# A change to a kernel

A Trainium2 kernel in raw Bass. Each change is traced through the code before it is run; then its result is given, and at the end why.

## The inputs

From the reference program:

~~~python
D_MODEL = 1024
BATCH = 1
SEQ = 512
DEPTH = 2
DEC_BATCH = 8
DEC_SEQ = 8
PAST_LEN = 2048
PAGE_SIZE = 128
N_HEADS = 16
HEAD_DIM = D_MODEL // N_HEADS
KV_HEADS = 2
GROUP = N_HEADS // KV_HEADS
IDX_HEADS = 8
IDX_DIM = 64
TOPK_MAX = 256
WINDOW = 128
N_BUCKETS = 32
MAX_DISTANCE = 128
D_FF = 2688
RMS_EPS = 1e-6
Q_BLOCK = 128
N_A_LAYERS = (DEPTH + 1) // 2
N_B_LAYERS = DEPTH // 2
QW = N_HEADS * HEAD_DIM
KVW = KV_HEADS * HEAD_DIM
A_SPLITS = (QW, QW + KVW, QW + 2 * KVW, QW + 2 * KVW + IDX_HEADS * IDX_DIM,
            QW + 2 * KVW + IDX_HEADS * IDX_DIM + IDX_DIM)
A_IN = A_SPLITS[-1] + IDX_HEADS
B_SPLITS = (QW, QW + KVW)
B_IN = QW + 2 * KVW
NEG = float(np.finfo(np.float32).min)
kernel_name = 'hybrid_dsa_swa_macaron_step'
_drawn_inputs = setup_inputs
def setup_inputs(seed: int = 0) -> dict:
    key = jax.random.key(seed)
    ks = jax.random.split(key, 18)
    n_pages = PAST_LEN // PAGE_SIZE
    n_pool = (5 * DEC_BATCH * n_pages) // 4
    def nrm(k, shape, scale=1.0):
        return jax.random.normal(k, shape, jnp.float32) * scale
    page_table = jax.random.permutation(ks[5], n_pool)[:DEC_BATCH * n_pages].reshape(DEC_BATCH, n_pages).astype(jnp.int32)
    return {
        'x_prompt': nrm(ks[0], (BATCH, SEQ, D_MODEL)),
        'x_sample': nrm(ks[1], (DEC_BATCH, DEC_SEQ, D_MODEL)),
        'cache_kv': nrm(ks[2], (N_A_LAYERS, n_pool, PAGE_SIZE, 2, KV_HEADS, HEAD_DIM)),
        'cache_idx': nrm(ks[3], (N_A_LAYERS, n_pool, PAGE_SIZE, IDX_DIM)),
        'state_win_kv': nrm(ks[4], (N_B_LAYERS, DEC_BATCH, WINDOW, 2, KV_HEADS, HEAD_DIM)),
        'page_table': page_table,
        'rel_bias': nrm(ks[6], (N_BUCKETS, N_HEADS), 0.5),
        'ffn_norm': 1.0 + nrm(ks[7], (DEPTH, 2, D_MODEL), 0.1),
        'ffn_w_gate': nrm(ks[8], (DEPTH, 2, D_MODEL, D_FF), D_MODEL ** -0.5),
        'ffn_w_up': nrm(ks[9], (DEPTH, 2, D_MODEL, D_FF), D_MODEL ** -0.5),
        'ffn_w_down': nrm(ks[10], (DEPTH, 2, D_FF, D_MODEL), D_FF ** -0.5),
        'mix_norm': 1.0 + nrm(ks[11], (DEPTH, D_MODEL), 0.1),
        'a_w_in': nrm(ks[12], (N_A_LAYERS, D_MODEL, A_IN), D_MODEL ** -0.5),
        'a_w_out': nrm(ks[13], (N_A_LAYERS, QW, D_MODEL), QW ** -0.5),
        'b_w_in': nrm(ks[14], (N_B_LAYERS, D_MODEL, B_IN), D_MODEL ** -0.5),
        'b_w_out': nrm(ks[15], (N_B_LAYERS, QW, D_MODEL), QW ** -0.5),
        'b_sinks': nrm(ks[16], (N_B_LAYERS, N_HEADS)),
        'final_norm': 1.0 + nrm(ks[17], (D_MODEL,), 0.1),
    }
def setup_inputs(seed=0):
    import zlib
    import numpy as np
    out = dict(_drawn_inputs(seed))
    spreads = {}
    factors = {'b_sinks': 5.248}
    for name, (base, spread) in spreads.items():
        noise = np.random.default_rng([zlib.crc32(name.encode()), seed]).standard_normal(out[name].shape)
        drawn = base * np.exp(spread * noise) if base else spread * noise
        out[name] = jnp.asarray(drawn.astype(out[name].dtype))
    for name, factor in factors.items():
        out[name] = (out[name] * factor).astype(out[name].dtype)
    return out
~~~

## The kernel

This version passes the check below. Parts that the changes do not touch are left out, as marked.

~~~python
import math
from contextlib import ExitStack
import concourse.bass as bass
import numpy as np
from concourse import mybir
F32 = mybir.dt.float32
F32R = mybir.dt.float32r
BF16 = mybir.dt.bfloat16
ALU = mybir.AluOpType
ACT = mybir.ActivationFunctionType
AX = mybir.AxisListType.X
P = 128
D = 1024
ND = D // P
SEQ = 512
NQT = SEQ // P
NB, NT = 8, 8
# ... lines 18 to 23 stand in the diff
HEADS, HD, KVH = 16, 64, 2
GRP = HEADS // KVH
IH, IDIM = 8, 64
PAST, PAGE = 2048, 128
NPG = PAST // PAGE
NPOOL = 5 * NB * NPG // 4
KEYS = PAST + NT
NEAR = P + NT
TOPK_P = min(256, SEQ // 4)
# ... lines 33 to 38 left out
NBUCK, MAXD = 32, 128
# ... lines 40 to 42 left out
SEGK = PAST // HALVES
SEGW = SEGK + NT
RING = 3
DB = NF // RING
GU_CHUNKS, DN_CHUNKS = 2 * NF, ND * RING
A_CHUNKS, B_CHUNKS = 1 + IH // 2 + 2 + GRP, 2 + GRP
def layout():
    at, chunk, acc, event = {}, 0, 0, 1
    for name, chunks, accs, events in (
# ... lines 52 to 54 left out
        at[name] = (chunk, acc, event)
        chunk, acc, event = chunk + chunks, acc + accs, event + events
    return at
class Steps:
    def __init__(self, eng, sem):
        self.eng, self.sem, self.n, self.i, self.per = eng, sem, 0, None, 0
    def mark(self, ins):
        ins.then_inc(self.sem, 1)
        self.n += 1
    def settle(self):
        self.eng.wait_ge(self.sem, self.n if self.i is None else self.i * self.per + self.n)
    def done(self, ins):
        self.mark(ins)
        self.settle()
    def loop(self, i, per):
        self.i, self.per, self.first = i, per, self.n
    def end(self, times):
        assert self.n == self.first + self.per
        self.n, self.i = self.first + self.per * times, None
def mixer_memory(sb, L):
    m = {}
    def mb(c, name, shape, dt=F32):
        m[name] = sb(c, name + L, shape, dt)
    with ExitStack() as c:
        mb(c, "kT", [P, TOK])
        mb(c, "kvtok", [P, NTT, 2 * KVW])
        if L == "A":
            with ExitStack() as c2:
                mb(c2, "rS", [P, 2, SEQ])
# ... lines 84 to 100 left out
        if L == "A":
            with ExitStack() as c2:
                mb(c2, "pmask", [P, NQT - 1, SEQ], BF16)
                mb(c2, "scs", [P, SEGW])
                mb(c2, "scw", [P, SEGW])
                mb(c2, "kiw", [P, NTT, IDIM + IH])
                mb(c2, "wis", [P, NQT, IH])
                mb(c2, "scp1", [P, 2 * P])
                mb(c2, "cmask", [P, P])
                mb(c2, "rep", [P, P])
                mb(c2, "tailm", [P, NT])
            with ExitStack() as c2:
                mb(c2, "kv2", [P, NPG, 2 * KVW])
            mb(c, "kv2room", [P, NPG * 2 * KVW])
            with ExitStack() as c2:
                mb(c2, "kic", [P, NB, NPG // 2, PAGE])
            with ExitStack() as c2:
                mb(c2, "kv0", [P, NPG, 2 * KVW])
                mb(c2, "kv1", [P, NPG, 2 * KVW])
            with ExitStack() as c2:
                mb(c2, "kv0room", [P, NPG * 2 * KVW])
                mb(c2, "p", [P, 2, KVH, SEQ])
                mb(c2, "pt", [P, KVH, NQT, P])
                mb(c2, "otok", [P, GRP, KVH, HD])
            mb(c, "kvroom", [P, 2 * NPG * 2 * KVW])
            with ExitStack() as c2:
                mb(c2, "pairm", [P, NB, NS])
            mb(c, "maskS", [P, SEGW], BF16)
            mb(c, "lists", [P, HALVES, TOPK_S])
            mb(c, "cut", [P, 8])
            mb(c, "selb", [P, NB, P], BF16)
            with ExitStack() as c2:
# ... lines 133 to 145 stand in the diff
                    mb(c3, "qiT", [P, IH // 2, TOK])
                    mb(c3, "qiS", [P, NB, 2, NS])
            with ExitStack() as c2:
                mb(c2, "KT", [P, PAST])
                mb(c2, "ps", [P, KEYS])
                mb(c2, "pts", [P, NPG + 1, P])
                mb(c2, "os", [P, P])
        else:
            mb(c, "kv", [P, NB, 2 * KVW])
# ... lines 155 to 157 left out
            mb(c, "qT", [P, GRP, TOK])
            mb(c, "strip", [P, KVH, GRP, 2 * P])
            mb(c, "vT", [P, TOK])
            mb(c, "p", [P, 2, KVH, SEQ])
# ... lines 162 to 166 left out
            mb(c, "ptsn", [NT, NB, P])
            mb(c, "os", [P, NB, P])
    return m
def bass_hybrid_step(nc, io):
    at = layout()
    ctx = ExitStack()
    with ctx:
        def sb(c, name, shape, dt=F32):
            return c.enter_context(nc.sbuf_tensor(name, shape, dt))
# ... lines 176 to 183 stand in the diff
        ssum = sb(ctx, "ssum", [P, TOK])
        sq = sb(ctx, "sq", [P, TOK])
        ident = sb(ctx, "ident", [P, P])
        identb = sb(ctx, "identb", [P, P], BF16)
# ... lines 188 to 196 stand in the diff
            xtok = sb(c, "xtok", [P, NTT, D])
            grows = sb(c, "grows", [7 * ND, P])
            tabx = sb(c, "tabx", [NBUCK + 1, HEADS])
            coef = sb(c, "coef", [NBUCK + 1, GW])
            gvec = sb(c, "gvec", [HEADS, GW])
        mixers = {L: mixer_memory(sb, L) for L in "AB"}
        psum = ctx.enter_context(nc.psum_tensor("psum", [P, 8, SEQ], F32))
        bank = [psum[:, k, :] for k in range(8)]
        PS = [psum[:, 2 * k:2 * k + 2, :] for k in range(4)]
        sample_logits = psum[:, 0:4, :].rearrange("p k c -> p (k c)")
# ... lines 207 to 211 left out
        acc_evac = sem("acc_evac")
# ... lines 213 to 233 left out
        MS = {L: {k: sem(k + L) for k in both + only[L]} for L in "AB"}
# ... lines 235 to 237 left out
            n = dict(ffn=GU_CHUNKS + DN_CHUNKS, inA=A_CHUNKS, inB=B_CHUNKS, out=ND)
            return used(at[name][0] + n[name if name in n else name[:3]] - 1)
        def gh_base(name):
            return NF * int(name[3]) + 1
        norm_of = {0: 0, 1: 4, 2: 1, 3: 2, 4: 5, 5: 3}
        STAT = PS[3]
        def halves(ap):
            return ap.rearrange("p (h t) -> p h t", h=2)
# ... lines 246 to 252 stand in the diff
            def chunk(n, i, per, parts):
                s = n % RING
                sp.wait_ge(w_split, n + 1 + per * i)
                for dst, src in parts(WST[s]):
                    sp.dma_start(dst, src).then_inc(stage_in[s], 16)
            def cols(w, c0, width=P):
                v = w.rearrange("(b p) n -> p b n", p=P)
                def parts(st):
                    d = st[:, 0:ND * width].rearrange("p (b c) -> p b c", b=ND)
                    return [(d[h * 64:h * 64 + 64], v[h * 64:h * 64 + 64, :, bass.ds(c0, width)]) for h in range(2)]
# ... lines 263 to 269 left out
            def ffn(name, l, s):
                n0 = at[name][0]
                wg, wu, wd = io["ffn_w_gate"][l, s], io["ffn_w_up"][l, s], io["ffn_w_down"][l, s]
                with sp.Fori(0, NF // RING) as i:
# ... lines 274 to 278 left out
                with sp.Fori(0, ND) as i:
                    for q in range(RING):
                        def parts(st):
                            d = st[:, 0:DB * P].rearrange("p (b c) -> p b c", b=DB)
# ... lines 283 to 287 left out
            def project_out(name, w, first, last):
                n0 = at[name][0]
                v = w.rearrange("(n g d) m -> n d g m", n=KVH, d=HD)
                for t in range(first, last):
# ... lines 292 to 299 left out
            def gather_keys(b):
                for j, page in enumerate(pages_of(b)):
# ... lines 302 to 304 left out
            def gather_last_keys(i):
# ... lines 306 to 309 left out
                for j, page in enumerate(pages):
# ... lines 311 to 325 left out
            def kv_pages(b):
# ... lines 327 to 336 left out
                for j, page in enumerate(pages_of(b)):
# ... lines 338 to 340 left out
            for dst, src in ((grows[0:4 * ND, :], io["ffn_norm"].rearrange(
# ... lines 342 to 344 left out
                sp.dma_start(dst, src).then_inc(const_in, 16)
# ... lines 346 to 352 left out
            for c, parts in enumerate(todo):
# ... lines 354 to 366 left out
            for c, parts in enumerate(todo):
# ... lines 368 to 371 left out
        def _(pool):
            pool.memset(warm[:, 0:1], 0.0).then_inc(w_split, RING)
            pool.memset(warm[:, 1:2], 0.0).then_inc(w_used, RING)
            pool.memset(warm[:, 2:3], 0.0).then_inc(acc_evac, RING)
            pool.memset(warm[:, 3:4], 0.0).then_inc(gh_ready, 1)
            pool.dma_start(identb[:, :], io["c_ident"]).then_inc(identb_in, 16)
            def split(n, i, per, width):
# ... lines 379 to 384 left out
                nc.gpsimd.tensor_copy(WSP[s][:, 0, 0:width], WST[s][:, 0:width]).then_inc(w_hi, 1)
                pool.wait_ge(w_hi, n + 1 + k)
                nc.gpsimd.tensor_tensor(WSP[s][:, 1, 0:width], WST[s][:, 0:width],
                                        WSP[s][:, 0, 0:width].bitcast(F32), ALU.subtract).then_inc(w_split, 1)
            def ffn(name):
                n0 = at[name][0]
                with pool.Fori(0, NF // RING) as i:
                    for j in range(2 * RING):
                        split(n0 + j, i, 2 * RING, ND * P)
                with pool.Fori(0, ND) as i:
                    for q in range(RING):
                        split(n0 + GU_CHUNKS + q, i, RING, DB * P)
            ffn("ffn0")
            for c in range(A_CHUNKS):
                split(at["inA"][0] + c, None, 0, ND * (IDIM + IH) if c == 0 else ND * P)
# ... lines 400 to 403 left out
            for dst, src in ((slice(0, NS), slice(NS, P)), (slice(NS, P), slice(0, NS))):
                pool.dma_start(lists[dst, 1, :], lists[src, 0, :]).then_inc(MS["A"]["lists_in"], 16)
            for t in range(ND):
                split(at["outA"][0] + t, None, 0, ND * P)
            ffn("ffn1")
            ffn("ffn2")
            for c in range(B_CHUNKS):
                split(at["inB"][0] + c, None, 0, ND * P)
            for t in range(ND):
                split(at["outB"][0] + t, None, 0, ND * P)
            ffn("ffn3")
# ... lines 415 to 427 stand in the diff
                    ins = mm(STAT[:, h, 0:HALF], ones[:, :], sq[:, h * HALF:(h + 1) * HALF], start=d == 0,
                             stop=d == ND - 1)
                return ins
            def statistics(e):
                if e == 0:
                    square_sums(ND - 1).then_inc(stat_done, 1)
                    return
                pe.wait_ge(sq_used, 8 * e + 8)
                for h in range(2):
                    ins = mm(STAT[:, h, 0:HALF], ones[:, :], ssum[:, h * HALF:(h + 1) * HALF], start=True, stop=True)
                ins.then_inc(stat_done, 1)
            def project(n, a, i, per, width, fresh=None):
                k = 0 if i is None else per * i
                pe.wait_ge(w_split, n + 1 + RING + k)
                pe.wait_ge(acc_evac, a + 1 + k)
                if fresh is not None:
                    pe.wait_ge(x_upd, 8 * fresh - 1)
# ... lines 445 to 451 stand in the diff
                for j in range(2 * RING):
                    project(n0 + j, a0 + j, None, 0, P, e if j == 0 else None)
                    if j == 0:
                        statistics(e - 1)
                with pe.Fori(1, NF // RING) as i:
                    for j in range(2 * RING):
                        project(n0 + j, a0 + j, i, 2 * RING, P)
                aend = a0 + GU_CHUNKS
                pe.wait_ge(acc_evac, aend - 1 + RING)
                with pe.Fori(0, ND // 2) as i:
                    for j in range(2):
                        pe.wait_ge(x_upd, 8 * e + j - 1 + 2 * i)
                        for q in range(RING):
                            n = n0 + GU_CHUNKS + j * RING + q
# ... lines 466 to 472 stand in the diff
                n0, _, e = at[name]
                for t in range(ND):
                    n = n0 + t
                    if t > 1:
# ... lines 477 to 483 stand in the diff
            def mixer_new_rows(m, ms, a, first_bank):
                pe.wait_ge(acc_evac, a + RING)
                for t in range(NTT):
                    w = min(P, TOK - t * P)
                    if t > 1:
                        pe.wait_ge(ms["kvt_sb"], t - 1)
                    bk = bank[6 + t % 2]
                    nc.tensor.transpose(bk[0:w, 0:P], m["kT"][:, t * P:t * P + w], ident[:, :])
                    nc.tensor.transpose(bk[0:w, P:2 * P], m["vT"][:, t * P:t * P + w], ident[:, :])\
                        .then_inc(ms["kvt_ps"], 1)
                for h in range(2):
                    pe.wait_ge(ms["kvt_sb"], NTT - 1 + h)
                    bk = bank[6 + (NTT + h) % 2]
                    for k in range(NB // 2):
                        b = h * NB // 2 + k
                        ins = nc.tensor.transpose(bk[0:NT, k * P:(k + 1) * P],
                                                  m["vT"][:, SEQ + b * NT:SEQ + (b + 1) * NT], ident[:, :])
                    ins.then_inc(ms["vnew_ps"], 1)
            def prompt_attention(L, m, ms, aend):
                units = [(i, g) for i in range(NQT) for g in range(GRP)]
                pe.wait_ge(acc_evac, aend + RING)
                pe.wait_ge(ms["kvt_sb"], NTT)
                pe.wait_ge(ms["vnew_sb"], 2)
                def logits(u):
                    i, g = units[u]
                    k0, nk = key_range(L, i)
                    if u > 1:
                        pe.wait_ge(ms["p_set"], 2 * (u - 1))
                    masked = L == "A" and i > 0
                    if masked:
                        pe.wait_ge(ms["pmask_set"], i)
                        pe.wait_ge(identb_in, 16)
                        for n in range(KVH):
                            mm(PS[u % 2][:, n, 0:nk], identb[:, :], m["pmask"][:, i - 1, 0:nk], start=True, stop=False)
                    for n in range(KVH):
                        h = slice(n * HD, (n + 1) * HD)
                        ins = mm(PS[u % 2][:, n, 0:nk], m["qT"][h, g, i * P:(i + 1) * P], m["kT"][h, k0:k0 + nk],
# ... lines 521 to 524 left out
                for u, (i, g) in enumerate(units):
                    k0, nk = key_range(L, i)
# ... lines 527 to 538 left out
                    for n in range(KVH):
# ... lines 540 to 542 left out
                        for k in range(nk // P):
                            ins = mm(bank[6 + n][:, g * HD:(g + 1) * HD], m["pt"][:, n, k, :],
# ... lines 545 to 555 left out
            def paged_sample_attention(m, ms):
                LG = sample_logits
# ... lines 558 to 561 left out
                def keys(b, c):
# ... lines 563 to 569 left out
                    for k, j in enumerate(pages):
# ... lines 571 to 573 left out
                def logits(b, c):
# ... lines 575 to 577 left out
                    q, k0 = m["qbd"][:, b, :], c * SEQ
                    h, s0 = slice(k0 // SEGK * NS, (k0 // SEGK + 1) * NS), k0 % SEGK
                    mm(LG[:, k0:k0 + SEQ], m["selb"][h, b, :], m["maskS"][h, s0:s0 + SEQ], start=True, stop=False)
                    ins = mm(LG[:, k0:k0 + SEQ], q, m["KT"][:, k0:k0 + SEQ], start=False, stop=True)
                    ins.then_inc(ms["qkS_ps"], 1)
                def new_logits():
                    for b in range(NB):
                        at_ = slice(b * NT, (b + 1) * NT)
                        mm(bank[7][:, at_], m["selb"][NS:P, b, :], m["maskS"][NS:P, SEGK:SEGW], start=True, stop=False)
                        ins = mm(bank[7][:, at_], m["qbd"][:, b, :], m["kT"][:, SEQ + b * NT:SEQ + (b + 1) * NT],
                                 start=False, stop=True)
                    ins.then_inc(ms["newS_ps"], 1)
                def weights_transposed(b, k):
# ... lines 591 to 594 left out
                    for c, j in enumerate(PT_TILES[k]):
# ... lines 596 to 680 left out
            def key_weights(m, ms, a0):
                pe.wait_ge(acc_evac, a0 + 2 + 1 + RING)
# ... lines 683 to 692 left out
            def indexer(m, ms, a0):
                def prompt_dots(v):
                    i, c = 1 + v // 4, v % 4
                    if v < 2:
                        pe.wait_ge(acc_evac, a0 + 3 + v + 1 + RING)
# ... lines 698 to 745 left out
            mm(bank[7][0:HEADS, 0:GW], tabx[:, :], coef[:, :], start=True, stop=True).then_inc(g_ps, 1)
# ... lines 747 to 790 left out
            aend = a0 + A_CHUNKS
# ... lines 792 to 806 left out
            aend = a0 + B_CHUNKS
# ... lines 808 to 825 left out
        def _(act):
            fn = nc.scalar.activation
            steps = Steps(act, act_step)
            def update(e, layer=None):
                def high(d):
                    fn(XH[:, d, :], X[:, d, :], ACT.Copy, scale=gain(norm_of[e], d)).then_inc(xh_done, 1)
                def square(d):
                    if e or d:
                        act.wait_ge(sq_used, 8 * e + d)
                    fn(sq[:, :], X[:, d, :], ACT.Square).then_inc(sq_done, 1)
# ... lines 836 to 846 left out
            def root(e):
                act.wait_ge(var_done, e + 1)
                fn(rstd[:, :], rstd[:, :], ACT.Sqrt).then_inc(sd_done, 1)
            def ffn(name):
                n0, a0, e = at[name]
                root(e - 1)
                with act.Fori(0, NF // RING) as i:
                    for j in range(RING):
                        act.wait_ge(acc_evac, RING + a0 + 2 * j + 1 + 2 * RING * i)
# ... lines 856 to 902 left out
            def paged_sample_attention(m, ms):
# ... lines 904 to 910 left out
                def exps(b):
                    act.wait_ge(ms["nmS_set"], b + 1)
                    for c in range(PARTS):
# ... lines 914 to 916 left out
                        src = sample_logits[:, at_] if c < KT_GROUPS else m["newS"][:, b, :]
# ... lines 918 to 939 left out
            for t in range(NTT):
                src = io["x_prompt"][0, t * P:(t + 1) * P, :] if t < NQT else \
                    io["x_sample"].rearrange("b t d -> (b t) d")
                act.dma_start(xtok[0:src.shape[0], t, :], src).then_inc(x_in, 16)
# ... lines 944 to 959 left out
            for name, key in (("pairm", "c_pairm"), ("cmask", "c_cmask"), ("rep", "c_rep"), ("tailm", "c_tailm")):
                dst = m[name]
                dst = dst.rearrange("p a b -> p (a b)") if name == "pairm" else dst[:, :]
                act.dma_start(dst, io[key]).then_inc(ms["mix_in"], 16)
# ... lines 964 to 982 left out
            for kind, k in INDEX_ORDER:
                if kind == "prompt":
# ... lines 985 to 988 left out
                    fn(m["rP"][:, k % 2, :, 0:w], PS[k % 2][:, :, 0:w], ACT.Relu, scale=IDIM ** -0.5)\
                        .then_inc(ms["rP_set"], 1)
                else:
# ... lines 992 to 994 left out
                    fn(m["rS"][:, k % 2, :], bank[6 + k % 2][:, :], ACT.Relu, scale=IDIM ** -0.5)\
                        .then_inc(ms["rS_set"], 1)
            hi = slice(IDIM, 2 * IDIM)
            act.wait_ge(ms["dotsS_ps"], SAMPLE_DOTS + 1)
            act.wait_ge(ms["r_usedS"], SAMPLE_DOTS - 1)
            fn(m["rS"][hi, 0, 0:NS], bank[7][hi, 0:NS], ACT.Relu, scale=IDIM ** -0.5).then_inc(ms["rS_set"], 1)
# ... lines 1001 to 1023 left out
            sinks, last = io["b_sinks"][0], io["rel_bias"][NBUCK - 1]
            for dst, src in ((m["wm"][:, :], io["c_wmask"]), (m["wmS"][:, :], io["c_wmaskS"])):
                act.dma_start(dst, src).then_inc(ms["mix_in"], 16)
            with nc.allow_non_contiguous_dma(reason="16 numbers, spread over the rows of the heads"):
                for row, wide, tall in ((sinks, m["nsink"], m["nsinkS"][:, :]), (last, m["es"], m["esS"][:, 0:1])):
# ... lines 1029 to 1047 left out
            for t in range(NTT):
                w = min(P, TOK - t * P)
                for h in range(2):
                    k = 2 * t + h
                    act.wait_ge(fin_ps, k + 1)
                    fn(xtok[0:w, t, h * SEQ:(h + 1) * SEQ], PS[k % 3][0:w, 0, :], ACT.Copy).then_inc(fin_sb, 1)
                act.wait_ge(fin_sb, 2 * t + 2)
                dst = io["y_prompt"][0, t * P:(t + 1) * P, :] if t < NQT else \
                    io["y_sample"].rearrange("b t d -> (b t) d")
                act.dma_start(dst, xtok[0:w, t, :]).then_inc(y_out, 16)
            act.wait_ge(y_out, 16 * NTT)
        @block.vector
        def _(dve):
            tt, stt, ts = nc.vector.tensor_tensor, nc.vector.scalar_tensor_tensor, nc.vector.tensor_scalar
            steps = Steps(dve, dve_step)
            def low(e, d):
                dve.wait_ge(xh_done, 8 * e + d + 1)
                stt(XL[:, d, :], X[:, d, :], gain(norm_of[e], d), XH[:, d, :].bitcast(F32), ALU.mult, ALU.subtract)\
                    .then_inc(xl_done, 1)
            def load_x():
                for d in range(ND):
                    dve.wait_ge(xt_done, d + 1)
                    nc.vector.tensor_copy(X[:, d, 0:SEQ], PS[d % RING][:, 0, :])
                    nc.vector.tensor_copy(X[:, d, SEQ:TOK], PS[d % RING][:, 1, 0:NS]).then_inc(x_upd, 1)
# ... lines 1072 to 1077 stand in the diff
                    if d == 0:
                        nc.vector.tensor_copy(ssum[:, :], sq[:, :]).then_inc(sq_used, 1)
                    else:
                        dve.wait_ge(sq_used, 8 * e + d)
                        tt(ssum[:, :], ssum[:, :], sq[:, :], ALU.add).then_inc(sq_used, 1)
                for d in range(ND):
                    if deferred and d == ND - 1:
# ... lines 1085 to 1091 stand in the diff
                    if e in norm_of and (not deferred or d == ND - 1):
                        low(e, d)
                    add_squares(d)
            def rms(e):
                dve.wait_ge(stat_done, e + 1)
                if e == 0:
                    dve.sem_inc(sq_used, 1)
                ts(halves(rstd[:, :]), STAT[:, :, 0:HALF], 1.0 / D, EPS, ALU.mult, ALU.add).then_inc(var_done, 1)
                dve.wait_ge(sd_done, e + 1)
                nc.vector.reciprocal(rstd[:, :], rstd[:, :]).then_inc(rstd_done, 1)
                dve.wait_ge(rstd_done, e + 1)
            def ffn(name):
# ... lines 1104 to 1119 stand in the diff
                        f = bass.ds(i * RING + j, 1)
                        steps.done(nc.vector.tensor_copy(GH[:, f, :].rearrange("p a t -> p (a t)"), us[:, :]))
                        tt(GL[:, f, :].rearrange("p a t -> p (a t)"), us[:, :],
                           GH[:, f, :].rearrange("p a t -> p (a t)").bitcast(F32), ALU.subtract).then_inc(gh_ready, 1)
                steps.end(NF // RING)
                dve.wait_ge(gh_ready, gh_base(name) + NF)
# ... lines 1126 to 1137 stand in the diff
                dve.wait_ge(acc_evac, aend + RING)
                for n in range(KVH):
                    h = slice(n * HD, (n + 1) * HD)
                    dst = m["qbd"][h].rearrange("p b (n g t) -> p n g b t", n=KVH, g=GRP)[:, n]
                    ins = nc.vector.tensor_copy(dst, m["qT"][h, :, SEQ:TOK].rearrange("p g (b t) -> p g b t", b=NB))
                ins.then_inc(ms["qbd_set"], 1)
            def prompt_attention(L, m, ms, between, after):
                units = [(i, g) for i in range(NQT) for g in range(GRP)]
                def finish(i):
                    dve.wait_ge(ms["p_set"], 2 * GRP * (i + 1))
                    rs, ri = m["rs"][:, i], m["ri"][:, i]
                    if L == "B":
                        dve.wait_ge(ms["es_set"], i + 1)
                        steps.done(tt(rs, rs, m["es"][:, :, :], ALU.add))
                    steps.done(nc.vector.reciprocal(ri, rs))
                    dve.wait_ge(ms["pv_ps"], 2 * GRP * (i + 1))
                    for n in range(KVH):
                        tt(m["otok"][:, :, n, :], bank[6 + n].rearrange("p (g d) -> p g d", g=GRP),
                           m["ri"][:, i, n, :].unsqueeze(2).to_broadcast([P, GRP, HD]), ALU.mult)\
                            .then_inc(ms["o_evac"], 1)
                    for h in range(2):
                        dve.wait_ge(ms["ot_ps"], 2 * i + h + 1)
                        s = (slice(0, P), slice(4 * h, 4 * h + 4), slice(i * P, (i + 1) * P))
                        src = bank[4 + h].rearrange("p (g t) -> p g t", g=4)
                        steps.done(nc.vector.tensor_copy(XH[s], src))
                        tt(XL[s], src, XH[s].bitcast(F32), ALU.subtract).then_inc(ms["ot_evac"], 1)
                for u, (i, g) in enumerate(units):
                    if g == 0:
                        between(i)
                    k0, nk = key_range(L, i)
                    w = min(nk, 2 * P)
                    dve.wait_ge(ms["qk_ps"], u + 1)
                    near = PS[u % 2][:, :, nk - w:nk]
                    steps.done(tt(near, near, m["strip"][:, :, g, 2 * P - w:2 * P], ALU.add))
                    nm = m["nm"][:, i, :, g]
                    ins = nc.vector.tensor_reduce(nm, PS[u % 2][:, :, 0:nk], AX, ALU.max, negate=True)
                    if L == "B":
                        steps.done(ins)
                        ins = tt(nm, nm, m["nsink"][:, :, g], ALU.min)
                    ins.then_inc(ms["nm_set"], 1)
                    if L == "B" and g == GRP - 1:
# ... lines 1179 to 1181 left out
                        tt(m["es"][:, :, :], m["nm"][:, i], m["nsink"][:, :, :], ALU.subtract).then_inc(ms["es_in"], 1)
# ... lines 1183 to 1186 left out
            def paged_sample_attention(m, ms):
                LG = sample_logits
                def maxima(b, c):
                    dve.wait_ge(ms["qkS_ps"], KT_GROUPS * b + c + 1)
                    part = LG[:, c * SEQ:(c + 1) * SEQ]
                    if c == KT_GROUPS - 1:
                        near = part[:, SEQ - P:SEQ]
                        steps.done(tt(near, near, m["biasS"][:, 0:P], ALU.add))
                    steps.mark(nc.vector.tensor_reduce(m["nmP"][:, b, c:c + 1], part, AX, ALU.max, negate=True))
                    if c == KT_GROUPS - 1:
                        steps.settle()
# ... lines 1198 to 1209 left out
                def outputs(b):
                    dve.wait_ge(ms["otS_ps"], b + 1)
                    part = []
                    for n in range(KVH):
                        h = slice(n * HD, (n + 1) * HD)
                        c = OT_AT.start + n * HD
                        part.append((bank[7][h, c:c + HD].rearrange("p (g t) -> p g t", g=GRP),
                                     (h, slice(0, GRP), slice(SEQ + b * NT, SEQ + (b + 1) * NT))))
                    for src, s in part:
                        steps.mark(nc.vector.tensor_copy(XH[s], src))
                    steps.settle()
                    for src, s in part:
                        ins = tt(XL[s], src, XH[s].bitcast(F32), ALU.subtract)
                    ins.then_inc(ms["otS_evac"], 1)
                dve.wait_ge(ms["newS_ps"], 1)
                tt(m["newS"][:, :, :], bank[7][:, 0:NB * NT].rearrange("p (b t) -> p b t", b=NB),
                   m["biasS"][:, P:NEAR].unsqueeze(1).to_broadcast([P, NB, NT]), ALU.add).then_inc(ms["newS_set"], 1)
                dve.wait_ge(ms["newS_set"], 1)
                steps.mark(nc.vector.tensor_reduce(m["nmP"][:, :, PARTS - 1], m["newS"][:, :, :], AX, ALU.max,
# ... lines 1229 to 1231 left out
                for b in range(NB):
# ... lines 1233 to 1240 left out
                    steps.done(nc.vector.tensor_reduce(m["rsS"][:, b:b + 1], m["rsP"][:, b, :], AX, ALU.add))
                    steps.done(nc.vector.reciprocal(ri, m["rsS"][:, b:b + 1]))
                    dve.wait_ge(ms["pvS_ps"], b + 1)
                    ts(m["os"][:, :], bank[7][:, PV_AT], ri, None, ALU.mult).then_inc(ms["osS_set"], 1)
                outputs(NB - 1)
            def window_sample_attention(m, ms):
                for k, group in enumerate(LOGIT_GROUPS):
# ... lines 1248 to 1253 left out
                    tt(nm, nm, m["nsinkS"][:, :].to_broadcast([P, n]), ALU.min).then_inc(ms["nmS_set"], 1)
# ... lines 1255 to 1264 left out
                for half in range(2):
                    dve.wait_ge(ms["pvS_ps"], half + 1)
                    of = slice(half * HALF_B, (half + 1) * HALF_B)
                    tt(m["os"][:, of, :], bank[(4, 0)[half]].rearrange("p (b d) -> p b d", b=HALF_B),
                       m["riS"][:, of].unsqueeze(2).to_broadcast([P, HALF_B, P]), ALU.mult).then_inc(ms["osS_set"], 1)
                for half in range(2):
                    dve.wait_ge(ms["otS_ps"], half + 1)
                    part = []
                    for n in range(KVH):
                        h = slice(n * HD, (n + 1) * HD)
                        src = bank[1 + half][h, :].rearrange("p (b c) -> p b c", b=HALF_B)[:, :, n * HD:(n + 1) * HD]
                        t0 = SEQ + half * HALF_B * NT
                        high, low = (Z[h, 0:GRP, t0:t0 + HALF_B * NT].rearrange("p g (b t) -> p g b t", b=HALF_B)
# ... lines 1278 to 1300 left out
            for c in range(IH // 2):
                project(n0 + 1 + c, a0 + 1 + c, [(both, m["qiT"][:, c, :], 1.0)])
                dve.wait_ge(acc_evac, a0 + 1 + c + 1 + RING)
                for src in range(2):
                    h = 2 * c + src
                    for dst in range(2):
                        s, d = slice(src * 64, src * 64 + 64), slice(dst * 64, dst * 64 + 64)
                        ins = nc.vector.tensor_copy(m["qiS"][d, :, dst, h * NT:(h + 1) * NT],
                                                    m["qiT"][s, c, SEQ:TOK].rearrange("p (b t) -> p b t", b=NB))
# ... lines 1310 to 1312 left out
            for half, at_ in ((lo, slice(0, NS)), (hi, slice(NS, P))):
                ins = tt(m["wbl"][half, :, at_], bank[5][half, 0:NS].unsqueeze(1).to_broadcast([NS, NB, NS]),
                         m["pairm"][half, :, :], ALU.mult)
            ins.then_inc(ms["wbl_set"], 1)
            dve.wait_ge(ms["kiw_sb"], 1)
            steps.mark(ts(m["wis"][:, :, :], m["kiw"][:, 0:NQT, IDIM:IDIM + IH], IH ** -0.5, None, ALU.mult))
            scs = m["scs"]
            steps.mark(nc.vector.memset(scs[0:NS, SEGK:SEGW], TAKEN))
            steps.mark(nc.vector.memset(m["cut"][0:NS, 0:1], 0.0))
            steps.mark(nc.vector.memset(m["cut"][NS:P, 0:1], 1.0))
            steps.settle()
            scp = {1: m["scp1"][:, 0:2 * P], 2: sq[:, 0:3 * P], 3: ssum[:, 0:4 * P]}
            def add_scores(v):
                i, c = 1 + v // 4, v % 4
                dve.wait_ge(ms["rP_set"], v + 1)
                for e in range(2):
                    h = 2 * c + e
                    r, w = m["rP"][:, v % 2, e, 0:(i + 1) * P], m["wis"][:, i, h:h + 1]
                    if h == 0:
                        ins = ts(scp[i], r, w, None, ALU.mult)
                    else:
                        dve.wait_ge(ms["r_usedP"], 2 * v + e)
                        ins = stt(scp[i], r, w, scp[i], ALU.mult, ALU.add)
                    ins.then_inc(ms["r_usedP"], 1)
                if c == 3:
                    dve.wait_ge(ms["r_usedP"], 2 * v + 2)
                    diag = scp[i][:, i * P:(i + 1) * P]
                    steps.done(tt(diag, diag, m["cmask"][:, :], ALU.add))
            def sample_scores(q):
                if q < HALVES:
                    dve.wait_ge(ms["r_usedS"], (q + 1) * NB)
                    nc.vector.tensor_copy(scs[:, q * SEQ:(q + 1) * SEQ], bank[4 + q][:, :]).then_inc(ms["s_evac"], 1)
                else:
                    dve.wait_ge(ms["r_usedS"], SAMPLE_DOTS + 1)
                    tt(scs[NS:P, SEGK:SEGW], bank[6][NS:P, 0:NT], m["tailm"][NS:P, :], ALU.add)\
# ... lines 1348 to 1352 left out
            def sample_step(k):
                top = m["lists"][:, 0, k // 2 * 8:k // 2 * 8 + 8]
                src = m["scw"] if k > 1 else scs
                if k % 2 == 0:
                    return nc.vector.max(top, src[:, :])
                return nc.vector.match_replace(m["scw"][:, :], top, src[:, :], TAKEN)
            def prompt_rounds(blocks, first, count):
                done = {}
                for k in range(2 * first, 2 * (first + count)):
                    for i in blocks:
                        if i in done:
                            dve.wait_ge(dve_step, done[i])
                        steps.mark(prompt_step(i, k))
                        done[i] = steps.n
                steps.settle()
            def sample_rounds(first, count):
                for k in range(2 * first, 2 * (first + count)):
                    steps.done(sample_step(k))
            def select(i):
                ts(m["pmask"][:, i - 1, 0:(i + 1) * P], scp[i], TAKEN / 2, MASK, ALU.is_gt, ALU.mult)\
# ... lines 1373 to 1386 left out
            for k, (dst, factor) in enumerate(outs):
                project(n0 + c + k, a0 + c + k, [(both, dst, factor)])
# ... lines 1389 to 1401 left out
            def selections(u):
                if u in sample_units:
                    sample_rounds(taken + sample_units.index(u), 1)
                    if u == sample_units[-1]:
                        dve.sem_inc(ms["lists_set"], 1)
                if u == early:
                    sample_cut()
                if u == early + 1:
                    sample_ties()
                if u == early + 2:
                    sample_mask()
                if u == early + 3:
                    block_diagonal(m, ms, a0 + A_CHUNKS)
            cut = m["cut"]
            seg, top, above, level, need = (cut[:, c:c + 1] for c in range(5))
            own, other = m["lists"][:, 0, :], m["lists"][:, 1, :]
            rank, scw = m["rank"][:, :], m["scw"][:, :]
            def sample_cut():
                dve.wait_ge(ms["lists_in"], 32)
                K = TOPK_S
                pair = m["rank"][:, 0:K + 1]
                steps.mark(tt(pair[:, 0:K - 1], own[:, 0:K - 1], other[:, K - 2::-1], ALU.min))
                steps.mark(nc.vector.tensor_copy(pair[:, K - 1:K + 1], m["lists"][:, :, K - 1]))
                steps.settle()
                steps.done(nc.vector.tensor_reduce(top, pair, AX, ALU.max))
                flags = m["rank"][:, 0:2 * K]
                steps.mark(ts(flags, m["lists"][:, :, :].rearrange("p a k -> p (a k)"), top, None, ALU.is_gt))
                same = m["rank"][:, 2 * K:3 * K]
                steps.mark(ts(same, other, top, None, ALU.is_equal))
                steps.settle()
                steps.mark(nc.vector.tensor_reduce(above, flags, AX, ALU.add))
                steps.mark(nc.vector.tensor_reduce(level, same, AX, ALU.add))
                steps.settle()
                steps.done(stt(need, level, seg, above, ALU.mult, ALU.add))
                steps.done(ts(need, need, -1.0, float(K), ALU.mult, ALU.add))
            def sample_ties():
                steps.done(ts(scw, scs[:, :], top, None, ALU.is_equal))
                steps.done(nc.vector.tensor_tensor_scan(rank, scw, scw, 0.0, ALU.add, ALU.max))
            def sample_mask():
                steps.done(stt(scw, rank, need, scw, ALU.is_le, ALU.mult))
                steps.done(stt(scw, scs[:, :], top, scw, ALU.is_le, ALU.subtract))
                ts(m["maskS"][:, :], scw, MASK, None, ALU.mult).then_inc(ms["maskS_set"], 1)
# ... lines 1444 to 1463 left out
            steps.mark(tt(m["nsink"][:, :, :], m["es"][:, :, :], m["nsink"][:, :, :], ALU.subtract))
            steps.mark(tt(m["nsinkS"][:, :], m["esS"][:, 0:1], m["nsinkS"][:, :], ALU.subtract))
            steps.mark(tt(m["biasS"][:, :], m["biasS"][:, :], m["wmS"][:, :], ALU.add))
            for n in range(KVH):
                far = m["strip"][:, n, :, 0:P]
                steps.mark(tt(far, far, m["wm"][:, :].unsqueeze(1).to_broadcast([P, GRP, P]), ALU.add))
            steps.settle()
# ... lines 1471 to 1476 left out
            for d in range(ND):
                stt(X[:, d, :], X[:, d, :], gain(6, d), rstd[:, :], ALU.mult, ALU.mult).then_inc(fin_x, 1)
# ... lines 1479 to 1484 left out
HALF_B = NB // 2
LOGIT_GROUPS = [list(range(NB))[k:k + 3] for k in range(0, NB, 3)]
def key_range(L, i):
    first = 0 if L == "A" else max(0, i - 1) * P
    return first, (i + 1) * P - first
KT_TILES = [list(range(NPG))[k:k + 4] for k in range(0, NPG, 4)]
PT_TILES = [list(range(NPG + 1))[k:k + 4] for k in range(0, NPG + 1, 4)]
KT_GROUPS, PT_GROUPS = len(KT_TILES), len(PT_TILES)
PARTS = PAST // SEQ + 1
KV_OF = ("kv0", "kv2", "kv1")
FIRST_KT_BANKS, PT_BANKS = (6, 5, 4, 6), (4, 5)
PV_AT, OT_AT = slice(P, 2 * P), slice(2 * P, 3 * P)
# ... lines 1497 to 1533 left out
_OUTS = [("y_prompt", (1, SEQ, D)), ("y_sample", (NB, NT, D)), ("new_kv_prompt", (1, 1, SEQ, 2, KVH, HD)),
         ("new_idx_prompt", (1, 1, SEQ, IDIM)), ("new_win_prompt", (1, 1, P, 2, KVH, HD)),
         ("new_kv_sample", (1, NB, NT, 2, KVH, HD)), ("new_idx_sample", (1, NB, NT, IDIM)),
         ("new_win_sample", (1, NB, P, 2, KVH, HD))]
def kernel(**inputs):
# ... lines 1539 to 1544 left out
    for name, a in given.items():
        arrays[f"in_{name}"] = a
        io[name] = nc.dram_tensor(f"in_{name}", a.shape, mybir.dt.from_np(a.dtype), kind="ExternalInput").ap()
    for name, shape in _OUTS:
        io[name] = nc.dram_tensor(f"out_{name}", shape, F32, kind="ExternalOutput").ap()
# ... lines 1550 to 1552 left out
~~~

## The check

Each version is built for the chip and then run in the instruction-level simulator with its race detector on. The run must end, and the outputs must be finite and agree with the reference within bounds. A version can fail by a data race, a semaphore race, a deadlock, NaN or inf, wrong values, a read of memory that it has not written, or a refusal by the build. The simulator fills memory that was never written with NaN and refuses most reads of bytes that still belong to an earlier tile.

## Change 1, to the kernel above

~~~diff
--- before.py
+++ after.py
@@ -18,6 +18,8 @@
 NS = NB * NT
 TOK = SEQ + NS
 HALF = TOK // 2
+BACK = SEQ // 2
+FRONT = TOK - BACK
 NTT = -(-TOK // P)
 FF = 2688
 NF = FF // P
@@ -133,13 +135,14 @@
                 mb(c2, "wbl", [P, NB, P])
             mb(c, "qbd", [P, NB, P])
             with ExitStack() as c2:
+                mb(c2, "rank", [P, SEGW])
+            with ExitStack() as c2:
                 mb(c2, "kist", [P, 2, NPG, IDIM])
                 mb(c2, "rP", [P, 2, 2, SEQ])
             with ExitStack() as c2:
                 mb(c2, "qT", [P, GRP, TOK])
                 with ExitStack() as c3:
                     mb(c3, "strip", [P, KVH, GRP, 2 * P])
-                    mb(c3, "rank", [P, SEGW])
                 with ExitStack() as c3:
                     mb(c3, "vT", [P, TOK])
                     mb(c3, "kiT", [P, TOK])
@@ -176,8 +179,8 @@
         def sem(name):
             return ctx.enter_context(nc.semaphore(name))
         X = sb(ctx, "X", [P, ND, TOK])
-        XH = sb(ctx, "XH", [P, ND, TOK], F32R)
-        XL = sb(ctx, "XL", [P, ND, TOK], F32R)
+        XS = sb(ctx, "XS", [P, 2, ND, TOK], F32R)
+        XH, XL = XS[:, 0], XS[:, 1]
         WST = [sb(ctx, f"WST{s}", [P, ND * P]) for s in range(RING)]
         WSP = [sb(ctx, f"WSP{s}", [P, 2, ND * P], F32R) for s in range(RING)]
         rstd = sb(ctx, "rstd", [P, TOK])
@@ -188,9 +191,10 @@
         ones = sb(ctx, "ones", [P, P])
         gains = sb(ctx, "gains", [P, 7 * ND])
         warm = sb(ctx, "warm", [P, 4])
+        tail = sb(ctx, "tail", [P, BACK])
         with ExitStack() as c:
-            GH = sb(c, "GH", [P, NF, TOK], F32R)
-            GL = sb(c, "GL", [P, NF, TOK], F32R)
+            GS = sb(c, "GS", [P, 2, NF, TOK], F32R)
+            GH, GL = GS[:, 0], GS[:, 1]
             gs = sb(c, "gs", [P, 2, TOK])
             us = sb(c, "us", [P, TOK])
         with ExitStack() as c:
@@ -246,7 +250,10 @@
         def gain(n, d):
             return gains[:, n * ND + d:n * ND + d + 1]
         def acc(k):
-            return PS[k % RING][:, :, 0:HALF]
+            k %= RING
+            return psum[:, 2 * k:2 * k + 2, :].rearrange("p k c -> p (k c)")[:, SEQ - FRONT:SEQ + BACK]
+        def back_parts(k):
+            return psum[:, 2 * (k % RING) + 1, :].rearrange("p (a t) -> p a t", a=2)
         block = ctx.enter_context(nc.Block())
         @block.sync
         def _(sp):
@@ -415,13 +422,15 @@
         @block.tensor
         def _(pe):
             mm = nc.tensor.matmul
-            def mm3(out, slot, b, width, H, L, first, last):
-                w = WSP[slot]
-                for k, (part, x) in enumerate(((0, H), (0, L), (1, H))):
-                    for h in range(2):
-                        ins = mm(out[0:width, h, :], w[:, part, b * width:(b + 1) * width],
-                                 x[:, h * HALF:(h + 1) * HALF], start=first and k == 0, stop=last and k == 2)
-                return ins
+            def mm3(k, slot, b, width, x, first, last):
+                c = slice(b * width, (b + 1) * width)
+                high, low = WSP[slot][:, 0, c], WSP[slot][:, 1, c]
+                front, back, split = acc(k)[0:width, 0:FRONT], acc(k)[0:width, FRONT:TOK], back_parts(k)[0:width]
+                mm(front, high, x[:, 0, 0:FRONT], start=first, stop=False)
+                mm(split, high, x[:, :, FRONT:TOK], start=first, stop=False)
+                mm(front, high, x[:, 1, 0:FRONT], start=False, stop=False)
+                mm(back, low, x[:, 0, FRONT:TOK], start=False, stop=last)
+                return mm(front, low, x[:, 0, 0:FRONT], start=False, stop=last)
             def square_sums(d):
                 pe.wait_ge(sq_done, d + 1)
                 for h in range(2):
@@ -445,7 +454,7 @@
                 for b in range(ND):
                     if fresh is not None:
                         pe.wait_ge(xl_done, 8 * (fresh - 1) + b + 1)
-                    ins = mm3(acc(a), n % RING, b, width, XH[:, b, :], XL[:, b, :], b == 0, b == ND - 1)
+                    ins = mm3(a, n % RING, b, width, XS[:, :, b, :], b == 0, b == ND - 1)
                 ins.then_inc(w_used, 1)
             def ffn(name):
                 n0, a0, e = at[name]
@@ -466,7 +475,7 @@
                             pe.wait_ge(w_split, n + 1 + RING + 2 * RING * i)
                             pe.wait_ge(gh_ready, gh_base(name) + DB * (q + 1))
                             for b in range(DB):
-                                ins = mm3(acc(aend + j), n % RING, b, P, GH[:, q * DB + b, :], GL[:, q * DB + b, :],
+                                ins = mm3(aend + j, n % RING, b, P, GS[:, :, q * DB + b, :],
                                           q == 0 and b == 0, q == RING - 1 and b == DB - 1)
                             ins.then_inc(w_used, 1)
             def project_out(name, aend):
@@ -477,7 +486,7 @@
                         pe.wait_ge(x_upd, 8 * e + t - 1)
                     pe.wait_ge(w_split, n + 1 + RING)
                     for b in range(ND):
-                        ins = mm3(acc(aend + t % 2), n % RING, b, P, XH[:, b, :], XL[:, b, :], b == 0, b == ND - 1)
+                        ins = mm3(aend + t % 2, n % RING, b, P, XS[:, :, b, :], b == 0, b == ND - 1)
                         if t == ND - 1 and b < ND - 1:
                             ins.then_inc(out_read, 1)
                     ins.then_inc(w_used, 1)
@@ -1072,6 +1081,16 @@
                     if d:
                         low(0, d - 1)
                 low(0, ND - 1)
+            def evacuate(k, rows, dst, factor):
+                r, low = rstd[rows, :], back_parts(k)[rows, 1, :]
+                if factor == 1.0:
+                    steps.mark(tt(dst, acc(k)[rows], r, ALU.mult))
+                    steps.mark(tt(tail[rows, :], low, r[:, FRONT:TOK], ALU.mult))
+                else:
+                    steps.mark(stt(dst, acc(k)[rows], factor, r, ALU.mult, ALU.mult))
+                    steps.mark(stt(tail[rows, :], low, factor, r[:, FRONT:TOK], ALU.mult, ALU.mult))
+                steps.settle()
+                return tt(dst[:, FRONT:TOK], dst[:, FRONT:TOK], tail[rows, :], ALU.add)
             def update(e, scale, aend, used_at, deferred=False):
                 def add_squares(d):
                     dve.wait_ge(sq_done, 8 * e + d + 1)
@@ -1085,7 +1104,9 @@
                         for c in range(ND - 2):
                             low(e, c)
                     dve.wait_ge(w_used, used_at(d))
-                    stt(halves(X[:, d, :]), acc(aend + d % 2), scale, halves(X[:, d, :]), ALU.mult, ALU.add)\
+                    steps.done(stt(X[:, d, :], acc(aend + d % 2), scale, X[:, d, :], ALU.mult, ALU.add))
+                    back = X[:, d, FRONT:TOK]
+                    stt(back, back_parts(aend + d % 2)[:, 1, :], scale, back, ALU.mult, ALU.add)\
                         .then_inc(x_upd, 1)
                     if e in norm_of and deferred and d == ND - 1:
                         low(e, d - 1)
@@ -1104,16 +1125,17 @@
                 n0, a0, e = at[name]
                 rms(e - 1)
                 with dve.Fori(0, NF // RING) as i:
-                    steps.loop(i, 2 * RING)
+                    steps.loop(i, 6 * RING)
                     for j in range(RING):
                         k = 2 * RING * i
                         a, n = a0 + 2 * j, n0 + 2 * j
                         g = gs[:, j % 2, :]
                         dve.wait_ge(w_used, used(n) + k)
-                        tt(halves(g), acc(a), halves(rstd[:, :]), ALU.mult).then_inc(acc_evac, 1)
+                        evacuate(a, slice(0, P), g, 1.0).then_inc(acc_evac, 1)
                         dve.wait_ge(w_used, used(n + 1) + k)
                         dve.wait_ge(gh_ready, gh_base(name) + j + RING * i)
-                        tt(halves(us[:, :]), acc(a + 1), halves(rstd[:, :]), ALU.mult).then_inc(acc_evac, 1)
+                        dve.wait_ge(acc_evac, RING + a + 1 + k)
+                        evacuate(a + 1, slice(0, P), us[:, :], 1.0).then_inc(acc_evac, 1)
                         dve.wait_ge(acc_evac, RING + a + 2 + k)
                         dve.wait_ge(silu_done, gh_base(name) + j + RING * i)
                         steps.done(tt(us[:, :], us[:, :], g, ALU.mult))
@@ -1126,12 +1148,11 @@
                 update(e, 0.5, a0 + GU_CHUNKS, lambda d: used(n0 + GU_CHUNKS + RING * d + RING - 1))
             def project(n, a, outs):
                 dve.wait_ge(w_used, used(n))
+                dve.wait_ge(acc_evac, RING + a)
                 for k, (rows, dst, factor) in enumerate(outs):
-                    src, r = acc(a)[rows], halves(rstd[rows, :])
-                    if factor == 1.0:
-                        ins = tt(halves(dst), src, r, ALU.mult)
-                    else:
-                        ins = stt(halves(dst), src, factor, r, ALU.mult, ALU.mult)
+                    if k:
+                        steps.done(ins)
+                    ins = evacuate(a, rows, dst, factor)
                 ins.then_inc(acc_evac, 1)
             def block_diagonal(m, ms, aend):
                 steps.done(nc.vector.memset(m["qbd"][:, :, :], 0.0))
~~~

### Trace

1. The diff, hunk by hunk.
   - Constants: `BACK` = 256 and `FRONT` = 576 − 256 = 320.
   - `mixer_memory`: `rank` leaves the nested scope behind `strip` and gets its own `with ExitStack() as c2:` right after `qbd`.
   - `XH`, `XL` become views of `XS`. `GH`, `GL` become views of `GS`. `tail` [128, 256] is new.
   - `acc` becomes a flat view over two banks, and `back_parts` is new.
   - `mm3` has five matmuls instead of six. Its three callers pass `XS` or `GS` slices.
   - `evacuate` is new, on Vector, with two marks, a settle and a final add.
   - `update` takes two steps per d.
   - `ffn` has `steps.loop(i, 6 * RING)` and one new `acc_evac` wait.
   - `project` has a new `acc_evac` wait and a `steps.done` between outs.

2. PSUM geometry. `acc(k)` is flat columns 512 − 320 = 192 to 768. Columns 192..511 lie in bank 2k and columns 0..255 in bank 2k+1. `back_parts` is bank 2k+1 as 2 × 256. `front` is 320 columns in one bank, `split` is 512 columns in one bank, and `back` is 256 columns in the lower half. No matmul crosses a bank. The moving operand `x[:, :, FRONT:TOK]` is 2 × 256 = 512 elements, the stated maximum. Its part step is 4608 elements for `XS` and 12096 for `GS`, inside 16 bits.

3. Do the start flags lose a sum? At b = 0, `front` starts bank 2k and `split` starts bank 2k+1, each once. `back` then follows with `start=False` and adds to the part with a=0. At b = 1..7 every start is False. The Trainium skill's PSUM page says that a first matmul clears the bits of its whole bank, and nothing else is open in either bank. The a=1 part never gets `stop=True`, but that page says the last flag has no observable effect on hardware. The sum is WhH + WhL + WlH: in front directly, in back as the two parts.

4. Evacuation. `dst` gets acc·r over 576 columns and `tail` gets the a=1 part·r. `steps.settle()` waits for both, and then the last 256 columns are added. The factor is applied to both parts. `update` does the same with `steps.done` between its two `stt`. `x_upd` rides on the second, so both bank reads precede PE reuse.

5. Step count in `ffn`: per j, two `evacuate` calls give 4 marks, the product 1 and the `GH` copy 1. That is 6 per j and 18 per trip, equal to 6 × 3. The assert in `end` holds.

6. Is `tail` overwritten while the final add still reads it? Acc a gives `acc_evac` = RING + a + 1, and the added `dve.wait_ge(acc_evac, RING + a + 1 + k)` stands before the second `evacuate`. The next j follows `RING + a + 2 + k`. In `project` the wait is `RING + a`, which means all earlier accs are done. Further outs have `steps.done(ins)`. This closes.

7. Could the final add have two SBUF inputs in different quadrants? It would if an out had `rows` low and `dst` high. `kiT` has 128 partitions while chunk 0 yields 64 key rows, so a duplicate is plausible. The outs of that chunk are left out, so nothing rests on this. For the printed `qiT` chunks `both` is used on both sides.

8. Space. `GS` and `XS` are the same bytes as before. `tail` adds 1024 B. The `qT` scope was 18432 + max(16384 + 4128, 17920) = 38944 B. Now it is 18432 + 17920 = 36352 B. Growth is negative where that scope sets the peak.

9. Where does `rank` lie now? SEGK = 2048/2 = 1024, taking HALVES as 2 (`lists` is swapped between two 64-partition halves), so SEGW = 1032 and `rank` is 4128 B. Its `ExitStack` closes before the next opens, so `kist`, then `qT`, then `KT` start at the same address. `qT[:, 0, :]` takes floats 0..575 and `qT[:, 1, :]` takes floats 576..1151. Thus `rank` covers all of g = 0 and tokens 0..455 of g = 1. Before, it lay behind `qT` and `strip` and shared nothing with `qT`.

10. Is `qT` dead when `rank` is written? `selections(u)` runs `sample_cut` at `early`, `sample_ties` at `early + 1`, `sample_mask` at `early + 2` and `block_diagonal` at `early + 3`. The `tensor_tensor_scan` in `sample_ties` writes all 1032 floats of `rank` on 128 partitions. Two units later `block_diagonal` executes `nc.vector.tensor_copy(dst, m["qT"][h, :, SEQ:TOK]...)`. For g = 0 that reads floats 512..575, which are now tie counts from the scan. Nothing printed rewrites `qT` between.

11. Consequence: `qbd` holds counts in place of the g = 0 sample queries, for both kv heads. The sample logits of mixer A come from `m["qbd"][:, b, :]`. The counts are finite, so finite but wrong attention goes to `y_sample`. Any unit of prompt attention after `early + 1` with g = 0 or 1 would also read a clobbered `m["qT"][h, g, i * P:(i + 1) * P]`.

12. Is there a race too? PE may run `logits(u + 1)` or `logits(u + 2)` while Vector writes `rank` after unit u. That meets the overlap only if a unit just after `early` has g = 0 or 1. For example, `early` near 22 would have it, and `early` near 27 would not. The value of `early` is left out. Earlier units are ordered by `dve.wait_ge(ms["qk_ps"], u + 1)`. Later ones, from `logits(u + 3)` on, follow through `nm_set` and `p_set`, so they are ordered and wrong.

13. Would the simulator refuse the read in step 10 as another tensor's bytes? That is possible. The bytes were written under `qT` first and then under `rank`, and both are hand-placed tensors. The Trainium skill does not say.

14. Weighing. The new matmul and evacuation scheme traces clean. The move of `rank` onto live `qT` is a fault on every schedule, through the Vector-only sequence of ties and then `block_diagonal`. A data race with PE reads of `qT` is the nearest rival and depends on the hidden `early`. An ownership refusal comes after it. The expected failure is finite wrong sample outputs.

Verdict before the run: it gives wrong values (chance of passing: 7 in 100).

### Result

The version read memory that it had not written, or went out of bounds.

~~~text
RuntimeError: Attempt to read data for sbuf tensor qTA (id: 80) accessed memory that's potentially conflicting with
  - rankA (line 178, 
~~~

## Trying a fix

Steps 9 and 10 found the fault: the refused read is of `qTA`, and `rankA` names the tensor laid over its g = 0 and part of its g = 1. The rank needs bytes dead until `sample_mask` ends. Those of `wbl`, before `qbd` is filled, are such bytes.

~~~diff
--- before.py
+++ after.py
@@ -134,7 +134,9 @@
             with ExitStack() as c2:
                 mb(c2, "wbl", [P, NB, P])
-            mb(c, "qbd", [P, NB, P])
             with ExitStack() as c2:
                 mb(c2, "rank", [P, SEGW])
+            with ExitStack() as c2:
+                mb(c2, "qbd", [P, NB, P])
+            mb(c, "rankroom", [P, SEGW])
             with ExitStack() as c2:
                 mb(c2, "kist", [P, 2, NPG, IDIM])
~~~

`rank` now shares bytes only with `wbl`, whose sample dots end before the scores are evacuated, and `qbd`, which `block_diagonal` clears after `sample_mask` has settled. `rankroom` holds 4128 B, so its 32 B beyond `qbd` stay clear of `qT`. That scope keeps its 2592 B saving, which outweighs 32 B plus the 1024 B of `tail`. The remaining risk is a hidden early use of `qbd` or a later fault in mixer B. Chance of passing: 85 in 100.

The patched version passed the check.

The run confirms that `rank` can lie where `wbl` was and `qbd` will be; it was not run on a chip. The patch cures the fault and gives up 32 B, with no wait added. The forecast that `rank` shares bytes only with `wbl` and `qbd` holds inside mixer A alone: `GS` and mixer B's tensors lie in scopes over the same region. That the last read of `wbl` precedes the scores' evacuation rests partly on left-out PE lines.

## Why change 1 failed

The rule that decides the case is the check's own: it refuses most reads of bytes that still belong to another tensor. Before the change `rank` opened inside the `qT` scope, after `strip`, and so lay beyond `qT`.

The message, as far as it is printed, does not name the reading instruction. It is likely the `block_diagonal` copy, or a PE `logits` read of g = 0 or 1 if one comes sooner.

A chip would be harmed as well (not run): the code puts tie counts where `block_diagonal` reads queries.

The trace in hindsight. Steps 9 and 10 reached the cause. Step 13 left open whether the read would be refused, and step 14 ranked finite wrong values first. The printed check says the simulator "refuses most reads of bytes that still belong to an earlier tile". Nothing printed writes `qT` between the scan and the copy, so the refusal comes at the first such read, before any output can be compared. That "both are hand-placed tensors" was taken as a reason for doubt, and it is none.

Step 11 is true of the units that it names but leaves out an earlier write: `sample_cut` at `early` already writes `pair`, `flags` and `same` into `rank`, from its first float on. How much of `qT` that covers depends on `TOPK_S`, which is left out.

Step 12's possible race with PE has the same overlap as its source, and the patched version does not have it.

To carry over. When an on-chip buffer moves to another allocation scope, list the tensors that now share its bytes and find any that is read after the buffer is written, with no new write of those bytes between. Look in the same way for a read of the buffer after one of them is written. Under this check most such reads are refused at once, before wrong values can reach an output.
